# A change to a kernel

A Trainium2 kernel in Tile. Each change is traced through the code before it is run; then its result is given, and at the end why.

## The inputs

From the reference program:

~~~python
D_MODEL = 2048
BATCH = 1
SEQ = 256
DEPTH = 1
CTX_LEN = 256
GRID_W = 64
D_CONV = D_MODEL // 2
CONV_WIDTH = 31
CONV_PAD = (CONV_WIDTH - 1) // 2
D_HGRN = D_MODEL // 2
HGRN_HEAD_DIM = 128
HGRN_HEADS = D_HGRN // HGRN_HEAD_DIM
HGRN_CHUNK = 64
D_FF = 4 * D_MODEL
N_MOD = 6
EPS = 1e-6
D_IN = 5 * D_HGRN + 2 * D_CONV + 2 * D_MODEL
kernel_name = 'hybrid_conformer_hgrn2_diffusion_block'
_drawn_inputs = setup_inputs
def setup_inputs(seed: int = 0) -> dict:
    key = jax.random.key(seed)
    ks = jax.random.split(key, 24)
    f32 = jnp.float32
    def nrm(k, shape, scale):
        return jax.random.normal(k, shape, f32) * scale
    def gain(k, shape):
        return 1.0 + 0.05 * jax.random.normal(k, shape, f32)
    return {
        'x': nrm(ks[0], (BATCH, SEQ, D_MODEL), 1.0),
        'c': nrm(ks[1], (BATCH, D_MODEL), 1.0),
        'ctx': nrm(ks[2], (BATCH, CTX_LEN, D_MODEL), 1.0),
        'c_ctx': nrm(ks[3], (D_MODEL,), 1.0),
        'w_mod': nrm(ks[4], (DEPTH, D_MODEL, N_MOD * D_MODEL), 0.5 * D_MODEL ** -0.5),
        'b_mod': nrm(ks[5], (DEPTH, N_MOD * D_MODEL), 0.02),
        'norm_pre_mix': gain(ks[6], (DEPTH, D_MODEL)),
        'norm_post_mix': gain(ks[7], (DEPTH, D_MODEL)),
        'norm_pre_mlp': gain(ks[8], (DEPTH, D_MODEL)),
        'norm_post_mlp': gain(ks[9], (DEPTH, D_MODEL)),
        'w_in': nrm(ks[10], (DEPTH, D_MODEL, D_IN), D_MODEL ** -0.5),
        'conv_dw_w': nrm(ks[11], (DEPTH, CONV_WIDTH, D_CONV), CONV_WIDTH ** -0.5),
        'conv_dw_b': nrm(ks[12], (DEPTH, D_CONV), 0.02),
        'conv_ln_g': gain(ks[13], (DEPTH, D_CONV)),
        'conv_ln_b': nrm(ks[14], (DEPTH, D_CONV), 0.02),
        'conv_pw_w': nrm(ks[15], (DEPTH, D_CONV, D_MODEL), D_CONV ** -0.5),
        'hgrn_lb_logits': nrm(ks[16], (2, DEPTH + 1, D_HGRN), 0.5),
        'hgrn_norm_g': gain(ks[17], (DEPTH, D_HGRN)),
        'hgrn_out_w': nrm(ks[18], (DEPTH, D_HGRN, D_MODEL), D_HGRN ** -0.5),
        'w_out': nrm(ks[19], (DEPTH, D_MODEL, D_MODEL), D_MODEL ** -0.5),
        'mlp_w1': nrm(ks[20], (DEPTH, D_MODEL, D_FF), D_MODEL ** -0.5),
        'mlp_w2': nrm(ks[21], (DEPTH, D_FF, D_MODEL), D_FF ** -0.5),
    }
def setup_inputs(seed=0):
    import zlib
    import numpy as np
    out = dict(_drawn_inputs(seed))
    spreads = {}
    factors = {'ctx': 5.557,
     'c_ctx': 6.981,
     'norm_pre_mix': 3.022,
     'norm_post_mix': 3.584,
     'norm_pre_mlp': 3.554,
     'norm_post_mlp': 3.82,
     'conv_dw_b': 20.792,
     'conv_ln_g': 23.655,
     'conv_ln_b': 61.48,
     'hgrn_lb_logits': 6.371,
     'hgrn_norm_g': 5.442}
    for name, (base, spread) in spreads.items():
        noise = np.random.default_rng([zlib.crc32(name.encode()), seed]).standard_normal(out[name].shape)
        drawn = base * np.exp(spread * noise) if base else spread * noise
        out[name] = __import__('jax').numpy.asarray(drawn.astype(out[name].dtype))
    for name, factor in factors.items():
        out[name] = (out[name] * factor).astype(out[name].dtype)
    return out
~~~

## The kernel

This version passes the check below. Parts that the changes do not touch are left out, as marked.

~~~python
import collections
from contextlib import ExitStack
import numpy as np
import concourse.bass as bass
import concourse.tile as tile
from concourse import mybir
F32 = mybir.dt.float32
F32R = mybir.dt.float32r
I32 = mybir.dt.int32
U8 = mybir.dt.uint8
AF = mybir.ActivationFunctionType
ALU = mybir.AluOpType
P = 128
T = 256
D = 2048
KT = D // P
DH = 1024
NH = 8
CW = 31
PAD = 15
GW = 64
ROWS = T // GW
# ... lines 23 to 29 stand in the diff
         ("dww", 8 * CW), ("dwb", 8), ("lng", 8), ("lnb", 8), ("lbl", 32), ("hng", 8), ("ident", 128), ("sel", 2)]
_OFF = {}
_o = 0
for _n, _w in _PACK:
# ... lines 34 to 40 stand in the diff
        self.items = []
        self.done = 0
        self.ready = collections.deque()
    def add(self, ap):
        self.items.append((ap, None))
    def add_gemv(self, ap, fn):
        self.items.append((ap, fn))
    def prepare(self):
        ap, fn = self.items[self.done]
# ... lines 50 to 56 stand in the diff
            return
        hi = kn.wp.tile([P, TW], F32R, name="whi", tag="whi", bufs=AHEAD)
        lo = kn.wp.tile([P, TW], F32R, name="wlo", tag="wlo", bufs=AHEAD)
        nc.scalar.activation(out=hi, in_=raw, func=AF.Copy)
        nc.vector.tensor_tensor(lo, raw, hi.bitcast(F32), op=ALU.subtract)
        self.ready.append((hi, lo))
    def next(self):
        while len(self.ready) < AHEAD and self.done < len(self.items):
            self.prepare()
        while self.done < len(self.items) and self.items[self.done][1] is not None:
            self.prepare()
        return self.ready.popleft()
class Kernel:
    def __init__(self, ctx, tc, a, out):
# ... lines 71 to 74 left out
        self.wp = ctx.enter_context(tc.tile_pool(name="wp", bufs=1))
        self.pg = ctx.enter_context(tc.tile_pool(name="pg", bufs=1))
        self.sp = ctx.enter_context(tc.tile_pool(name="sp", bufs=1))
        self.cp = ctx.enter_context(tc.tile_pool(name="cp", bufs=1))
        self.ps = ctx.enter_context(tc.tile_pool(name="ps", bufs=1, space=bass.MemoryType.PSUM))
        self.bg = collections.deque()
        self.credit = 0.0
    def push(self, gen):
        self.bg.append(gen)
        return gen
    def step(self):
# ... lines 86 to 89 left out
    def pump(self, us):
        self.credit = min(self.credit + us, 6.0)
        while self.bg and self.credit > 0:
            self.step()
    def finish(self, gen):
        while gen in self.bg:
            self.step()
        self.credit = max(self.credit, -3.0)
    def page(self, dt, name):
        return self.pg.tile([P, PAGE], dt, name=name, tag="page", bufs=NPAGE)
    def acc(self):
        return self.ps.tile([P, 512], F32, name="acc", tag="acc", bufs=4)
    def misc(self):
# ... lines 103 to 111 stand in the diff
    def pages(self, n, dt, name):
        return [self.page(dt, f"{name}{j}") for j in range(n)]
    def split(self, src, hi, lo):
        self.nc.scalar.activation(out=hi, in_=src, func=AF.Copy)
        self.nc.vector.tensor_tensor(lo, src, hi.bitcast(F32), op=ALU.subtract)
# ... lines 117 to 121 left out
    def blocks(self, n, x, nk, evac, us, group=2):
        for b0 in range(0, n, group):
            acc = self.acc()
            for j in range(group):
                o = acc[:, j * T:(j + 1) * T]
                for h in range(nk // 8):
                    hi, lo = self.stream.next()
                    for k8 in range(8):
                        k = 8 * h + k8
                        s = slice(k8 * P, (k8 + 1) * P)
                        self.mm3(o, (hi[:, s], lo[:, s]), x(k), k == 0, k == nk - 1)
                    if h < nk // 8 - 1 or j < group - 1:
# ... lines 134 to 146 stand in the diff
        v = self.v
        x2, c2 = self.pages(4, F32, "x"), self.pages(4, F32, "ctx")
        for src, dst in (("x", x2), ("ctx", c2)):
            for j in range(4):
                nc.gpsimd.dma_start(dst[j][:, :TW], a[src][:, j * TW:(j + 1) * TW])
        masks = self.cp.tile([P, 7 * P], U8, name="masks")
        mi = self.page(I32, "masks_in")[:, :7 * P]
        nc.gpsimd.dma_start(mi, a["masks"])
        nc.vector.tensor_copy(masks, mi)
        self.masks = masks.rearrange("p (l t) -> p l t", l=7)
        self.ones = self.cp.tile([P, P], F32, name="ones")
        nc.vector.memset(self.ones, 1.0)
        self.mean = self.cp.tile([P, P], F32, name="mean")
# ... lines 160 to 173 stand in the diff
        s4v = s4.rearrange("p (k f) -> p f k", f=4)
        for i in range(2):
            self.split(sc[:, i * 16:(i + 1) * 16], s4v[:, 2 * i, :], s4v[:, 2 * i + 1, :])
        lbl = v["lbl"].rearrange("p (d l h) -> p d l h", d=2, l=2)
        self.lb = self.cp.tile([P, 16], F32, name="lb")
        self.lbm = self.cp.tile([P, 16], F32, name="lbm")
        mx = self.cp.tile([P, 16], F32, name="lb_mx")
        e2 = self.cp.tile([P, 32], F32, name="lb_e")
# ... lines 182 to 184 left out
        for l in range(2):
            nc.vector.tensor_tensor(e2v[:, l], lbl[:, :, l, :], mxv, op=ALU.subtract)
        nc.scalar.activation(out=e2, in_=e2, func=AF.Exp)
        nc.vector.tensor_tensor(mx, e2[:, 0:16], e2[:, 16:32], op=ALU.add)
        nc.vector.reciprocal(out=mx, in_=mx)
# ... lines 190 to 198 stand in the diff
            for _ in range(n):
# ... lines 200 to 223 stand in the diff
                st.add(a[nm][b])
        for b in range(32):
            st.add(a["wo"][b])
        def w1(q):
            for b in range(32):
                st.add(a["w1"][q * 32 + b])
                if b % 2:
                    gemv(1)
        def w2(q):
            for b in range(32):
                st.add(a["w2"][q * 32 + b])
        w1(0); w1(1); w2(0); w1(2); w2(1); w1(3); w2(2); w2(3)
        assert not gq
        bc = lambda r, n: r.rearrange("p (o t) -> p o t", o=1).broadcast_to([P, n, T])
# ... lines 238 to 255 stand in the diff
        Bv = B.rearrange("p (i k) -> p i k", i=2)
        for ch in range(4):
            for which in (1, 0):
                ps = self.misc()
                for kq in range(8):
                    hi, lo = st.next()
                    for k2 in range(2):
                        k = 2 * kq + k2
# ... lines 264 to 268 left out
                nc.scalar.copy(out=row, in_=ps[0:4, :])
                pt = self.misc()
                for j in range(4):
                    nc.tensor.matmul(pt[:, 2 * j:2 * j + 2], row[:, j * P:(j + 1) * P], v["sel"][0:4, :], start=True, stop=True)
                dst = Av if which else Bv
                ks = slice(4 * ch, 4 * ch + 4)
                bm = v["bmod"][:, which * KT + 4 * ch:which * KT + 4 * ch + 4]
                for i in range(2):
# ... lines 277 to 314 stand in the diff
                    hi, lo = st.next()
                    for i, o in ((1, aC), (0, aL)):
                        for k8 in range(8):
                            k = 8 * hf + k8
# ... lines 319 to 389 stand in the diff
        uhv = []
        for u in uh:
            nc.gpsimd.memset(u[:, :2 * ROWS * RW], 0.0)
            uhv += [u[:, j * ROWS * RW:(j + 1) * ROWS * RW].rearrange("p (r w) -> p r w", r=ROWS) for j in range(2)]
        uvv = uv[:, :4 * T].rearrange("p (b t) -> p b t", b=4)
        def ev_cv(b, acc):
            sg = self.at(cgp, b, 2)
            if b < 4:
                for j in range(2):
                    nc.vector.tensor_tensor(uhv[b + j][:, :, PAD:PAD + GW], acc[:, j * T:(j + 1) * T].rearrange("p (r w) -> p r w", r=ROWS),
                                            sg[:, j * T:(j + 1) * T].rearrange("p (r w) -> p r w", r=ROWS), op=ALU.mult)
            else:
                nc.vector.tensor_tensor(uvv[:, b - 4:b - 2, :], acc.rearrange("p (b t) -> p b t", b=2), sg.rearrange("p (b t) -> p b t", b=2), op=ALU.mult)
# ... lines 403 to 432 stand in the diff
            z, y = self.at(gp[0], b, 2), self.at(gp[1], b, 2)
            nc.vector.tensor_tensor(y, acc, y, op=ALU.mult)
            nc.vector.tensor_tensor(z, z, y, op=ALU.add)
            self.split(z, self.at(zh, b, 2), self.at(zl, b, 2))
        rx = lambda k: (self.at(self.rh, k), self.at(self.rl, k))
        self.blocks(16, rx, 8, ev_ho, 1.4)
        xr = self.pages(4, F32, "xr")
# ... lines 440 to 443 left out
        def sum_sq(acc, src, first):
            sq = self.small(512, "sq2")
            nc.scalar.activation(out=sq, in_=src, func=AF.Square)
            if first:
                nc.vector.tensor_copy(acc, sq)
            else:
                nc.vector.tensor_tensor(acc, acc, sq, op=ALU.add)
        def total(acc):
            ms = self.misc()
# ... lines 453 to 459 stand in the diff
            sum_sq(ss, acc, b == 0)
        zx = lambda k: (self.at(zh, k), self.at(zl, k))
        self.blocks(16, zx, KT, ev_wo, 1.4)
        mv = self.modv.rearrange("p (i k) -> p i k", k=KT)
        gag = self.cp.tile([P, KT], F32, name="gag")
        nc.vector.tensor_tensor(gag, mv[:, 2], v["g_qm"], op=ALU.mult)
        A2 = self.cp.tile([P, KT], F32, name="A2")
        nc.vector.scalar_tensor_tensor(A2, mv[:, 4], 1.0, v["g_pl"], op0=ALU.add, op1=ALU.mult)
        rs = total(ss)
# ... lines 469 to 477 left out
        rs = total(ss2)
# ... lines 479 to 490 left out
        def up(q):
            uh_, ul_ = [], []
            hid[q] = (uh_, ul_)
            def ev(b, acc):
                if b % PB == 0:
                    uh_.append(self.page(F32R, "hidh"))
                    ul_.append(self.page(F32R, "hidl"))
                r = self.small(512, "relu")
                nc.scalar.activation(out=r, in_=acc, func=AF.Relu)
                sq = self.small(512, "rsq")
                nc.scalar.activation(out=sq, in_=r, func=AF.Square)
                self.split(sq, self.at(uh_, b, 2), self.at(ul_, b, 2))
            self.blocks(16, h2x, KT, ev, 1.4)
        def down(q):
            uh_, ul_ = hid[q]
            def ev(b, acc):
                y = self.at(y2, b, 2)
                if q == 0:
                    nc.scalar.copy(out=y, in_=acc)
                    return
                nc.vector.tensor_tensor(y, acc, y, op=ALU.add)
                if q == 3:
                    sum_sq(ss3, y, b == 0)
                    for i in range(2):
                        yi = self.at(y2, b + i)
                        nc.vector.tensor_scalar(out=yi, in0=yi, scalar1=gag2[:, b + i:b + i + 1], scalar2=None, op0=ALU.mult)
            ux = lambda k: (self.at(uh_, k), self.at(ul_, k))
            self.blocks(16, ux, KT, ev, 1.4)
        up(0); up(1); down(0); up(2); down(1); up(3); down(2)
        gag2 = self.cp.tile([P, KT], F32, name="gag2")
        nc.vector.tensor_tensor(gag2, mv[:, 5], v["g_ql"], op=ALU.mult)
        down(3)
        rs = total(ss3)
        for b in range(0, KT, 2):
            y = self.at(y2, b, 2)
            nc.vector.tensor_tensor(kt_(y), kt_(y), bc(rs, 2), op=ALU.mult)
            nc.vector.tensor_tensor(y, y, self.at(xr, b, 2), op=ALU.add)
            nc.sync.dma_start(self.out[:, b * T:(b + 2) * T], y)
    def gemv(self, raw, i, k, h):
        nc = self.nc
        if k == 0:
            self.accv = self.page(F32, "gacc")
        acc = self.accv[:, :TW]
        s = self.sc[:, k:k + 1]
        if k == 0:
            nc.vector.tensor_scalar(out=acc, in0=raw, scalar1=s, scalar2=None, op0=ALU.mult)
        else:
            nc.vector.scalar_tensor_tensor(acc, raw, s, acc, op0=ALU.mult, op1=ALU.add)
        if k == KT - 1:
            ps = self.misc()
            for j in range(8):
# ... lines 542 to 677 stand in the diff
        dww = v["dww"].rearrange("p (b w) -> p b w", b=8)
        for b in range(8):
            o = self.at(y, b).rearrange("p (r w) -> p r w", r=ROWS)
            bias = v["dwb"][:, b:b + 1]
            if b < 4:
                nc.vector.tensor_scalar(out=o, in0=uhv[b][:, :, PAD:PAD + GW], scalar1=dww[:, b, PAD:PAD + 1], scalar2=bias, op0=ALU.mult, op1=ALU.add)
# ... lines 684 to 708 left out
        mu = self.small(T, "lnmu")
        nc.scalar.copy(out=mu, in_=m[:, :T])
        for j in range(2):
            nc.vector.tensor_tensor(kt_(y[j]), kt_(y[j]), bc(mu), op=ALU.subtract)
        yield 2.2
        sq = self.pages(2, F32, "lnsq")
        for j in range(2):
# ... lines 716 to 722 stand in the diff
        for b in range(8):
            o = self.at(y, b)
            nc.vector.tensor_scalar(out=o, in0=o, scalar1=v["lng"][:, b:b + 1], scalar2=v["lnb"][:, b:b + 1], op0=ALU.mult, op1=ALU.add)
        yield 1.6
# ... lines 727 to 737 stand in the diff
_IN = [("pack", (P, NPACK), F32), ("x", (P, KT * T), F32), ("ctx", (P, KT * T), F32), ("masks", (P, 7 * P), I32),
       ("wm0", (64, P, TW), F32), ("wm1", (128, P, TW), F32), ("wi0", (16, P, TW), F32), ("wi1", (160, P, TW), F32),
       ("wpw", (16, P, TW), F32), ("who", (16, P, TW), F32), ("wo", (32, P, TW), F32), ("w1", (128, P, TW), F32), ("w2", (128, P, TW), F32)]
def _masks():
# ... lines 742 to 750 stand in the diff
           hgrn_out_w, w_out, mlp_w1, mlp_w2):
    import concourse.bacc as bacc
    from concourse.bass_utils import run_bass_kernel_spmd
    f = lambda v: np.ascontiguousarray(np.asarray(v))
    cols = lambda v: f(v).reshape(-1, P).T
    def cb(w):
        w = f(w)
        kt, n = w.shape[0] // P, w.shape[1] // P
# ... lines 759 to 772 left out
    wm, wi, w2 = f(w_mod)[0], f(w_in)[0], f(mlp_w2)[0]
# ... lines 774 to 797 left out
~~~

## The check

Each version is built for the chip and then run in the instruction-level simulator with its race detector on. The run must end, and the outputs must be finite and agree with the reference within bounds. A version can fail by a data race, a semaphore race, a deadlock, NaN or inf, wrong values, a read of memory that it has not written, or a refusal by the build. The simulator fills memory that was never written with NaN and refuses most reads of bytes that still belong to an earlier tile. Tile gives a tile its slot at its first write; tiles of one tag take their slots in the order in which the code first writes them, while other ready work may be reordered; a deadlock over slots is found when the kernel is built.

## Change 1, to the kernel above

~~~diff
--- before.py
+++ after.py
@@ -23,7 +23,7 @@
 EPS = 1e-6
 TW = 1024
 PAGE = 1032
-NPAGE = 34
+NPAGE = 29
 AHEAD = 3
 PB = 4
 _PACK = [("c", 16), ("cc", 16), ("bmod", 96), ("g_pm", 16), ("g_qm", 16), ("g_pl", 16), ("g_ql", 16),
@@ -34,7 +34,7 @@
     _OFF[_n] = (_o, _w)
     _o += _w
 NPACK = _o
-LEVELS = (128, 64, 32, 16, 8, 4, 2, 1)
+LEVELS = (1, 2, 4, 8, 16, 32, 64)
 class Stream:
     def __init__(self, kn):
         self.kn = kn
@@ -50,7 +50,7 @@
         self.done += 1
         kn = self.kn
         nc = kn.nc
-        raw = kn.wp.tile([P, TW], F32, name="raw", tag="raw", bufs=4)
+        raw = kn.wp.tile([P, TW], F32, name="raw", tag="raw", bufs=5)
         nc.sync.dma_start(raw, ap)
         if fn is not None:
             fn(raw)
@@ -103,9 +103,9 @@
         return self.ps.tile([P, 512], F32, name="misc", tag="misc", bufs=4)
     def small(self, n, name):
         if n <= T:
-            return self.sp.tile([P, T], F32, name=name, tag="t1", bufs=5)[:, :n]
-        if n <= 520:
-            return self.sp.tile([P, 520], F32, name=name, tag="t2", bufs=8)[:, :n]
+            return self.sp.tile([P, T], F32, name=name, tag="t1", bufs=8)[:, :n]
+        if n <= 512:
+            return self.sp.tile([P, 512], F32, name=name, tag="t2", bufs=8)[:, :n]
         return self.page(F32, name)[:, :n]
     def at(self, pages, b, n=1):
         return pages[b // PB][:, (b % PB) * T:(b % PB + n) * T]
@@ -134,13 +134,12 @@
                         self.pump(us)
             evac(b0, acc)
             self.pump(us)
-    def rstd(self, ms, n, out, bufs_scale):
+    def rstd(self, ms, out, scale):
         nc = self.nc
-        nc.scalar.activation(out=out, in_=ms, func=AF.Ln, scale=bufs_scale, bias=self.eps)
-        nc.scalar.activation(out=out, in_=out, func=AF.Exp, scale=-0.5)
+        nc.scalar.activation(out=out, in_=ms, func=AF.Sqrt, scale=scale, bias=self.eps)
+        nc.vector.reciprocal(out=out, in_=out)
     def run(self):
         nc, a = self.nc, self.a
-        nc.scalar.preload_act_table_set("natural_log_exp_and_others")
         pack = self.cp.tile([P, NPACK], F32, name="pack")
         nc.sync.dma_start(pack, a["pack"])
         self.v = {n: pack[:, o:o + w] for n, (o, w) in _OFF.items()}
@@ -160,14 +159,10 @@
         nc.vector.memset(self.mean, 1.0 / DH)
         self.eps = self.cp.tile([P, 1], F32, name="eps")
         nc.vector.memset(self.eps, EPS)
-        self.zero = self.cp.tile([P, T], F32, name="zero")
-        nc.vector.memset(self.zero, 0.0)
         self.modv = self.cp.tile([P, 6 * KT], F32, name="modv")
         cc = pack[:, 0:32]
         sc = self.cp.tile([P, 32], F32, name="silu_c")
-        nc.scalar.activation(out=sc, in_=cc, func=AF.Exp, scale=-1.0)
-        nc.vector.tensor_scalar(out=sc, in0=sc, scalar1=1.0, scalar2=None, op0=ALU.add)
-        nc.vector.reciprocal(out=sc, in_=sc)
+        nc.scalar.activation(out=sc, in_=cc, func=AF.Sigmoid)
         nc.vector.tensor_tensor(sc, sc, cc, op=ALU.mult)
         self.sc = sc
         s4 = self.cp.tile([P, KT * 4], F32R, name="s4")
@@ -190,9 +185,12 @@
         nc.vector.tensor_tensor(self.lb, e2[:, 0:16], mx, op=ALU.mult)
         nc.vector.tensor_scalar(out=self.lbm, in0=self.lb, scalar1=-1.0, scalar2=1.0, op0=ALU.mult, op1=ALU.add)
         st = self.stream = Stream(self)
-        for c in (4, 0, 5, 1, 6, 2, 7, 3):
-            for kq in range(8):
-                st.add(a["wm0"][c * 8 + kq])
+        for c in range(4):
+            for which in (4, 0):
+                for kq in range(8):
+                    st.add(a["wm0"][(which + c) * 8 + kq])
+            for j in range(2):
+                st.add(a["wi0"][2 * c + j])
         gem = [(i, k, h) for i in range(4) for h in range(2) for k in range(KT)]
         gq = collections.deque(gem)
         def gemv(n):
@@ -200,24 +198,25 @@
                 if gq:
                     i, k, h = gq.popleft()
                     st.add_gemv(a["wm1"][(i * KT + k) * 2 + h], lambda raw, i=i, k=k, h=h: self.gemv(raw, i, k, h))
-        for j in range(16):
-            st.add(a["wi0"][j])
         def w_in(b):
             for h in range(2):
                 st.add(a["wi1"][2 * b + h])
-        for h in range(8):
+        def w_forget(h):
             for b in (h, 8 + h):
                 w_in(b)
                 gemv(4)
         for b in range(16, 32):
             w_in(b)
             gemv(1)
-        for b in range(40, 48):
+        for h in range(4):
+            w_forget(h)
+        for j in range(8, 16):
+            st.add(a["wi0"][j])
+        for h in range(4, 8):
+            w_forget(h)
+        for b in [*range(40, 48), *range(32, 40), *range(48, 80)]:
             w_in(b)
-            gemv(1)
-        for b in [*range(32, 40), *range(48, 80)]:
-            w_in(b)
-            if b % 5 < 1:
+            if b % 3 < 1:
                 gemv(1)
         for nm in ("wpw", "who"):
             for b in range(16):
@@ -238,18 +237,21 @@
         xn = []
         for nm, pg in (("x", x2), ("ctx", c2)):
             ms = self.misc()
-            for k in range(KT):
-                sq = self.small(T, "sq")
-                nc.scalar.activation(out=sq, in_=self.at(pg, k), func=AF.Square)
-                nc.tensor.matmul(ms[:, :T], self.ones, sq, start=(k == 0), stop=(k == KT - 1))
+            for j in range(4):
+                sq = self.page(F32, "sq")
+                nc.scalar.activation(out=sq[:, :TW], in_=pg[j][:, :TW], func=AF.Square)
+                for k in range(PB):
+                    nc.tensor.matmul(ms[:, :T], self.ones, sq[:, k * T:(k + 1) * T], start=(j + k == 0), stop=(j * PB + k == KT - 1))
             rs = self.small(T, "rs")
-            self.rstd(ms[:, :T], T, rs, 1.0 / D)
+            self.rstd(ms[:, :T], rs, 1.0 / D)
             for j in range(4):
                 xv = pg[j][:, :TW].rearrange("p (k t) -> p k t", t=T)
                 nc.vector.tensor_tensor(xv, xv, bc(rs, PB), op=ALU.mult)
             xn.append(pg)
         hh = [self.pages(4, F32R, f"h{i}") for i in range(2)]
         hl = [self.pages(4, F32R, f"l{i}") for i in range(2)]
+        def hx(i):
+            return lambda k: (self.at(hh[i], k), self.at(hl[i], k))
         A = self.cp.tile([P, 2 * KT], F32, name="A")
         Av = A.rearrange("p (i k) -> p i k", i=2)
         B = self.cp.tile([P, 2 * KT], F32, name="B")
@@ -277,38 +279,38 @@
                     nc.vector.tensor_tensor(dst[:, i, ks], pt[:, 0:8].rearrange("p (j i) -> p i j", i=2)[:, i], bm, op=ALU.add)
                     if which:
                         nc.vector.scalar_tensor_tensor(dst[:, i, ks], dst[:, i, ks], 1.0, v["g_pm"][:, ks], op0=ALU.add, op1=ALU.mult)
-            for i in (1, 0):
+            for i in (0, 1):
                 for k in range(4 * ch, 4 * ch + 4):
                     s = self.at(xn[i], k)
                     nc.vector.tensor_scalar(out=s, in0=s, scalar1=Av[:, i, k:k + 1], scalar2=Bv[:, i, k:k + 1], op0=ALU.mult, op1=ALU.add)
                 self.split(xn[i][ch][:, :TW], hh[i][ch][:, :TW], hl[i][ch][:, :TW])
-        def hx(i):
-            return lambda k: (self.at(hh[i], k), self.at(hl[i], k))
-        hlat, hctx = hx(0), hx(1)
-        self.vp = [self.pages(2, F32, f"v{i}") for i in range(2)]
-        for ch in range(2):
-            accs = [self.acc() for _ in range(4)]
-            for kq in range(8):
-                hi, lo = st.next()
-                for k2 in range(2):
-                    k = 2 * kq + k2
-                    s = slice(k2 * 512, (k2 + 1) * 512)
-                    for i in range(2):
-                        xh, xl = hx(i)(k)
-                        for tb in range(2):
-                            ts_ = slice(tb * P, (tb + 1) * P)
-                            o = accs[2 * i + tb]
-                            nc.tensor.matmul(o, xh[:, ts_], hi[:, s], start=(k == 0), stop=False)
-                            nc.tensor.matmul(o, xh[:, ts_], lo[:, s], start=False, stop=False)
-                            nc.tensor.matmul(o, xl[:, ts_], hi[:, s], start=False, stop=(k == KT - 1))
-                self.pump(3.0)
-            for i in range(2):
-                for tb in range(2):
-                    nc.scalar.copy(out=self.vp[i][tb][:, ch * 512:ch * 512 + 512], in_=accs[2 * i + tb])
-        self.pk = [None] * 4
-        self.S = self.pages(2, F32, "S")
-        gates = []
+            if ch == 0:
+                values = self.values(0, hx)
+            next(values)
+        self.hx = hx
+        hlat = hx(0)
+        for _ in values:
+            pass
+        self.qp = self.pages(2, F32, "q")
+        self.sg = self.pages(2, F32, "silu_g")
+        def ev_q(b, acc):
+            sg = self.small(512, "sg")
+            nc.scalar.activation(out=sg, in_=acc, func=AF.Sigmoid)
+            nc.vector.scalar_tensor_tensor(self.at(self.qp, b, 2), acc, P ** -0.5, sg, op0=ALU.mult, op1=ALU.mult)
+        def ev_g(b, acc):
+            sg = self.small(512, "sg")
+            nc.scalar.activation(out=sg, in_=acc, func=AF.Sigmoid)
+            for j in range(2):
+                s = slice(j * T, (j + 1) * T)
+                nc.vector.scalar_tensor_tensor(self.at(self.sg, b + j), acc[:, s], v["hng"][:, b + j:b + j + 1], sg[:, s], op0=ALU.mult, op1=ALU.mult)
+        self.blocks(8, hlat, KT, ev_q, 1.4)
+        self.blocks(8, hlat, KT, ev_g, 1.4)
+        self.on, self.oms = [], []
+        heads = []
         for h in range(NH):
+            if h == 4:
+                for _ in self.values(1, hx):
+                    self.pump(3.0)
             aL, aC = self.acc(), self.acc()
             for d in range(2):
                 for hf in range(2):
@@ -319,71 +321,18 @@
                             s = slice(k8 * P, (k8 + 1) * P)
                             self.mm3(o[:, d * T:(d + 1) * T], (hi[:, s], lo[:, s]), hx(i)(k), k == 0, k == KT - 1)
                     if (d, hf) != (1, 1):
-                        self.pump(2.6)
-            e = self.small(4 * T, "fg")
-            ev = e.rearrange("p (d i t) -> p d i t", d=2, i=2)
-            for i, o in ((1, aC), (0, aL)):
-                nc.scalar.activation(out=ev[:, :, i, :], in_=o.rearrange("p (d t) -> p d t", d=2), func=AF.Exp, scale=-1.0)
-            gates.append(self.push(self.forget(h, e)))
-            self.pump(2.6)
-        self.qp = self.pages(2, F32, "q")
-        qg = []
-        def silu_from(acc, dst, fin):
-            raw = self.small(512, "sraw")
-            e = self.small(512, "sexp")
-            nc.scalar.activation(out=e, in_=acc, func=AF.Exp, scale=-1.0)
-            nc.scalar.copy(out=raw, in_=acc)
-            nc.vector.tensor_scalar(out=e, in0=e, scalar1=1.0, scalar2=None, op0=ALU.add)
-            yield 0.4
-            nc.vector.reciprocal(out=e, in_=e)
-            yield 3.3
-            fin(raw, e)
-            yield 0.7
-        def ev_q(b, acc):
-            dst = self.at(self.qp, b, 2)
-            g = silu_from(acc, dst, lambda raw, e: nc.vector.scalar_tensor_tensor(dst, raw, P ** -0.5, e, op0=ALU.mult, op1=ALU.mult))
-            next(g)
-            qg.append(self.push(g))
-        self.blocks(8, hlat, KT, ev_q, 1.4)
-        for g in gates:
-            self.finish(g)
-        self.sg = self.pages(2, F32, "silu_g")
-        self.rh, self.rl = [], []
-        for g in qg:
-            self.finish(g)
-        hgen = [self.heads(hp) for hp in range(4)]
-        self.hq = collections.deque(hgen)
-        def ev_g(b, acc):
-            dst = self.at(self.sg, b, 2)
-            def fin(raw, e):
-                for j in range(2):
-                    s = slice(j * T, (j + 1) * T)
-                    nc.vector.scalar_tensor_tensor(dst[:, s], raw[:, s], v["hng"][:, b + j:b + j + 1], e[:, s], op0=ALU.mult, op1=ALU.mult)
-            g = silu_from(acc, dst, fin)
-            next(g)
-            self.bg.appendleft(g)
-            sgg.append(g)
-        sgg = []
-        for g in hgen[:2]:
-            self.push(g)
-        self.blocks(8, hlat, KT, ev_g, 1.4)
-        for g in hgen[2:]:
-            self.push(g)
+                        self.pump(3.4)
+            e = self.page(F32, "fg")
+            nc.scalar.activation(out=e[:, T:3 * T], in_=aL, func=AF.Sigmoid)
+            nc.scalar.activation(out=e[:, :TW].rearrange("p (i t) -> p i t", t=T)[:, 0::3, :], in_=aC.rearrange("p (d t) -> p d t", d=2), func=AF.Sigmoid)
+            heads.append(self.push(self.head(h, e, self.vp)))
+            if h % 4 == 3:
+                heads.append(self.push(self.readout(h // 4)))
+            self.pump(3.4)
         cgp = self.pages(2, F32, "cg")
-        cgg = []
         def ev_cg(b, acc):
-            dst = self.at(cgp, b, 2)
-            nc.scalar.activation(out=dst, in_=acc, func=AF.Exp, scale=-1.0)
-            def g():
-                nc.vector.tensor_scalar(out=dst, in0=dst, scalar1=1.0, scalar2=None, op0=ALU.add)
-                nc.vector.reciprocal(out=dst, in_=dst)
-                yield 3.7
-            gg = g()
-            self.bg.appendleft(gg)
-            cgg.append(gg)
+            nc.scalar.activation(out=self.at(cgp, b, 2), in_=acc, func=AF.Sigmoid)
         self.blocks(8, hlat, KT, ev_cg, 1.4)
-        for g in cgg:
-            self.finish(g)
         uh = self.pages(2, F32, "uh")
         uv = self.page(F32, "uv")
         RW = GW + 2 * PAD
@@ -403,30 +352,21 @@
         self.blocks(8, hlat, KT, ev_cv, 1.4)
         conv = self.push(self.conv(uhv, uvv))
         gp = [[], []]
-        gate = [[], []]
         def ev_gate(i):
             def ev(b, acc):
                 if b % PB == 0:
                     gp[i].append(self.page(F32, "gate"))
-                dst = self.at(gp[i], b, 2)
-                nc.scalar.activation(out=dst, in_=acc, func=AF.Exp, scale=-1.0)
-                def g():
-                    nc.vector.tensor_scalar(out=dst, in0=dst, scalar1=1.0, scalar2=None, op0=ALU.add)
-                    nc.vector.reciprocal(out=dst, in_=dst)
-                    yield 3.7
-                gate[i].append(self.push(g()))
+                nc.scalar.activation(out=self.at(gp[i], b, 2), in_=acc, func=AF.Sigmoid)
             return ev
         self.blocks(16, hlat, KT, ev_gate(0), 1.4)
         self.blocks(16, hlat, KT, ev_gate(1), 1.4)
         self.finish(conv)
-        for g in gate[0]:
-            self.finish(g)
         def ev_pw(b, acc):
             z = self.at(gp[0], b, 2)
             nc.vector.tensor_tensor(z, acc, z, op=ALU.mult)
         cx = lambda k: (self.at(self.ch, k), self.at(self.cl, k))
         self.blocks(16, cx, 8, ev_pw, 1.4)
-        for g in hgen + gate[1]:
+        for g in heads:
             self.finish(g)
         zh, zl = self.pages(4, F32R, "zh"), self.pages(4, F32R, "zl")
         def ev_ho(b, acc):
@@ -453,7 +393,7 @@
             for j in range(2):
                 nc.tensor.matmul(ms[:, :T], self.ones, acc[:, j * T:(j + 1) * T], start=(j == 0), stop=(j == 1))
             r = self.small(T, "rs")
-            self.rstd(ms[:, :T], T, r, 1.0 / D)
+            self.rstd(ms[:, :T], r, 1.0 / D)
             return r
         def ev_wo(b, acc):
             nc.scalar.copy(out=self.at(yp, b, 2), in_=acc)
@@ -542,136 +482,130 @@
                 nc.tensor.matmul(ps[:, j:j + 1], acc[:, j * P:(j + 1) * P], self.ones[:, 0:1], start=True, stop=True)
             o = (2 + i) * KT + 8 * h
             nc.vector.tensor_tensor(self.modv[:, o:o + 8], ps[:, 0:8], self.v["bmod"][:, o:o + 8], op=ALU.add)
-    def forget(self, h, e):
+    def values(self, ch, hx):
         nc = self.nc
-        hp, hi = h // 2, h % 2
-        if self.pk[hp] is None:
-            self.pk[hp] = (self.page(F32, f"sum{hp}"), self.page(F32, f"k{hp}"))
-            nc.vector.memset(self.pk[hp][0][:, :4 * 257].rearrange("p (j t) -> p j t", j=4)[:, :, 0:1], 0.0)
-        pv, kv = self.pkv(hp)
-        ev = e.rearrange("p (d i t) -> p d i t", d=2, i=2)
-        nc.vector.tensor_scalar(out=e, in0=e, scalar1=1.0, scalar2=None, op0=ALU.add)
-        yield 0.6
+        accs = [self.acc() for _ in range(4)]
+        for kq in range(8):
+            hi, lo = self.stream.next()
+            for k2 in range(2):
+                k = 2 * kq + k2
+                s = slice(k2 * 512, (k2 + 1) * 512)
+                for i in range(2):
+                    xh, xl = hx(i)(k)
+                    for tb in range(2):
+                        ts_ = slice(tb * P, (tb + 1) * P)
+                        o = accs[2 * i + tb]
+                        nc.tensor.matmul(o, xh[:, ts_], hi[:, s], start=(k == 0), stop=False)
+                        nc.tensor.matmul(o, xh[:, ts_], lo[:, s], start=False, stop=False)
+                        nc.tensor.matmul(o, xl[:, ts_], hi[:, s], start=False, stop=(k == KT - 1))
+            if kq % 2:
+                if kq == 7:
+                    self.vp = self.pages(2, F32, f"v{ch}")
+                    for i in range(2):
+                        for tb in range(2):
+                            nc.scalar.copy(out=self.vp[i][:, tb * 512:(tb + 1) * 512], in_=accs[2 * i + tb])
+                yield
+    def head(self, h, e, vp):
+        nc = self.nc
+        ev = e[:, :TW].rearrange("p (i t) -> p i t", t=T)
         for d in range(2):
-            s = e[:, d * 512:(d + 1) * 512]
-            nc.vector.reciprocal(out=s, in_=s)
-            yield 3.3
+            s = e[:, 2 * d * T:2 * (d + 1) * T]
             nc.vector.tensor_scalar(out=s, in0=s, scalar1=self.lbm[:, 8 * d + h:8 * d + h + 1], scalar2=self.lb[:, 8 * d + h:8 * d + h + 1],
                                     op0=ALU.mult, op1=ALU.add)
-            yield 0.4
-        lf = self.small(4 * T, "lf")
-        lfv = lf.rearrange("p (d i t) -> p d i t", d=2, i=2)
-        nc.scalar.activation(out=lf, in_=e, func=AF.Ln)
-        kc = self.small(2 * T, "kc")
-        kcv = kc.rearrange("p (d t) -> p d t", d=2)
-        nc.scalar.activation(out=kcv, in_=ev[:, :, 1, :], func=AF.Copy, scale=-1.0, bias=1.0)
-        nc.scalar.activation(out=kv[:, :, hi, :], in_=ev[:, :, 0, :], func=AF.Copy, scale=-1.0, bias=1.0)
-        pc = self.small(2 * 257, "pc")
-        pcv = pc.rearrange("p (d t) -> p d t", d=2)
-        nc.vector.memset(pcv[:, :, 0:1], 0.0)
-        for d in range(2):
-            nc.vector.tensor_tensor_scan(pcv[:, d, 1:257], lfv[:, d, 1, :], self.zero, 0.0, op0=ALU.add, op1=ALU.add)
-            nc.vector.tensor_tensor_scan(pv[:, d, hi, 1:257], lfv[:, d, 0, :], self.zero, 0.0, op0=ALU.add, op1=ALU.add)
-            yield 1.2
-        ec = self.small(2 * T, "ec")
-        nc.scalar.activation(out=ec[:, 0:T], in_=pcv[:, 0, 1:257], func=AF.Exp, scale=-1.0, bias=pcv[:, 0, 256:257])
-        nc.scalar.activation(out=ec[:, T:2 * T], in_=pcv[:, 1, 0:256], func=AF.Exp)
-        nc.vector.tensor_tensor(ec, ec, kc, op=ALU.mult)
+        yield 0.7
+        x6 = self.sp.tile([P, 6 * T], F32, name="x6", tag="x6", bufs=2)
+        nc.scalar.activation(out=x6[:, 0:2 * T], in_=e[:, 0:2 * T], func=AF.Copy, scale=-1.0, bias=1.0)
+        nc.scalar.activation(out=x6[:, 4 * T:6 * T], in_=e[:, 2 * T:4 * T], func=AF.Copy, scale=-1.0, bias=1.0)
+        q = self.at(self.qp, h)
+        nc.vector.tensor_tensor(x6[:, 2 * T:4 * T].rearrange("p (i t) -> p i t", t=T), ev[:, 2:0:-1, :],
+                                q.rearrange("p (o t) -> p o t", o=1).broadcast_to([P, 2, T]), op=ALU.mult)
+        ks = self.small(T, "ksum")
+        nc.vector.tensor_tensor(ks, x6[:, T:2 * T], x6[:, 4 * T:5 * T], op=ALU.add)
+        yield 1.0
+        sc = self.small(512, "sc")
+        sc4 = sc.rearrange("p (c t) -> p c t", c=4)
+        def halves(o, step, n, m):
+            return bass.AP(x6.tensor, x6.offset + o, [x6.ap[0], [2 * m, n // (2 * m)], [step + m, 2], [1, m]])
+        for n, m in enumerate((0, 1, 2, 4, 8, 16, 32, 64, 128)):
+            ps = self.misc()
+            if 0 < m < 128:
+                left = self.small(T, "left")
+                nc.scalar.copy(out=left.rearrange("p (n s m) -> p n s m", s=2, m=m), in_=halves(T, 3 * T, T, m))
+            for b in range(2):
+                if m == 0:
+                    w, r = ks[:, b * P:(b + 1) * P], q[:, b * P:(b + 1) * P]
+                elif m < 128:
+                    w, r = left[:, b * P:(b + 1) * P], halves(2 * T + b * P, T, P, m)
+                else:
+                    w = x6[:, T:T + P] if b == 0 else x6[:, 4 * T + P:5 * T]
+                    r = x6[:, 3 * T + P:4 * T] if b == 0 else x6[:, 2 * T:2 * T + P]
+                nc.tensor.matmul(ps[:, b * P:(b + 1) * P], w, r, start=True, stop=True)
+            pv = ps[:, :T].rearrange("p (b t) -> p b t", b=2)
+            if m == 0:
+                nc.scalar.copy(out=sc4[:, 0::3, :], in_=pv)
+            elif m == 128:
+                nc.scalar.copy(out=sc4[:, 1:3, :], in_=pv)
+            else:
+                nc.vector.copy_predicated(sc4[:, 0::3, :], self.masks[:, n - 1:n, :].broadcast_to([P, 2, P]), pv)
+            if m == 0:
+                yield 0.1
+                continue
+            lo = x6[:, 0:3 * T].rearrange("p (n w) -> p n w", w=2 * m)[:, :, 0:m]
+            hi = x6[:, 3 * T:6 * T].rearrange("p (n w) -> p n w", w=2 * m)[:, :, m:2 * m]
+            d = e[:, 0:4 * T].rearrange("p (n w) -> p n w", w=2 * m)
+            nb = 3 * T // (2 * m)
+            no = T // (2 * m)
+            nc.vector.tensor_tensor(lo, lo, d[:, 0:nb, m:m + 1].broadcast_to([P, nb, m]), op=ALU.mult)
+            nc.vector.tensor_tensor(hi, hi, d[:, no:no + nb, 0:1].broadcast_to([P, nb, m]), op=ALU.mult)
+            if m < 128:
+                nc.vector.tensor_tensor(d[:, :, 0:1], d[:, :, 0:1], d[:, :, m:m + 1], op=ALU.mult)
+            yield 1.6
         pt = self.misc()
-        for j in range(4):
-            nc.tensor.transpose(out=pt[:, j * P:(j + 1) * P], in_=ec[:, j * P:(j + 1) * P], identity=self.v["ident"])
-        kt = self.small(2 * T, "kt")
+        for j, o in enumerate((0, P, 5 * T, 5 * T + P)):
+            nc.tensor.transpose(out=pt[:, j * P:(j + 1) * P], in_=x6[:, o:o + P], identity=self.v["ident"])
+        kt = self.small(512, "kt")
         nc.scalar.copy(out=kt, in_=pt)
+        c = (h % 4) * P
         ps = self.misc()
         for d in range(2):
             for tb in range(2):
                 nc.tensor.matmul(ps[:, d * P:(d + 1) * P], kt[:, (2 * d + tb) * P:(2 * d + tb + 1) * P],
-                                 self.vp[1][tb][:, h * P:(h + 1) * P], start=(tb == 0), stop=(tb == 1))
-        nc.scalar.copy(out=self.at(self.S, h), in_=ps[:, 0:2 * P])
-        yield 0.6
-    def pkv(self, hp):
-        s, k = self.pk[hp]
-        return (s[:, :4 * 257].rearrange("p (d h t) -> p d h t", d=2, h=2),
-                k[:, :4 * T].rearrange("p (d h t) -> p d h t", d=2, h=2))
-    def heads(self, hp):
+                                 vp[1][:, tb * 512 + c:tb * 512 + c + P], start=(tb == 0), stop=(tb == 1))
+        st = self.small(T, "state")
+        nc.scalar.copy(out=st, in_=ps[:, 0:T])
+        yield 0.1
+        po = self.misc()
+        o = po[:, :T]
+        for d in range(2):
+            nc.tensor.matmul(o, st[:, d * P:(d + 1) * P], x6[:, (3 - d) * T:(4 - d) * T], start=(d == 0), stop=False)
+        for sb in range(2):
+            nc.tensor.matmul(o, vp[0][:, sb * 512 + c:sb * 512 + c + P], sc[:, sb * T:(sb + 1) * T], start=False, stop=(sb == 1))
+        if h % PB == 0:
+            self.on.append(self.page(F32, "o"))
+            self.oms.append(self.page(F32, "oms"))
+        nc.scalar.copy(out=self.at(self.on, h), in_=o)
+        sq = self.small(T, "osq")
+        nc.scalar.activation(out=sq, in_=o, func=AF.Square)
+        ms = self.misc()
+        nc.tensor.matmul(ms[:, :T], self.ones, sq, start=True, stop=True)
+        nc.scalar.copy(out=self.at(self.oms, h), in_=ms[:, :T])
+        yield 0.1
+    def readout(self, j):
         nc = self.nc
-        pv, kv = self.pkv(hp)
-        q = self.at(self.qp, 2 * hp, 2)
-        sc = self.small(4 * 512 // 2, "sc")
-        sc4 = sc.rearrange("p (h c t) -> p h c t", h=2, c=4)
-        for m in LEVELS:
-            x = self.small(4 * T, "lr")
-            xv = x.rearrange("p (w h n s m) -> p w h n s m", w=2, h=2, s=2, m=m)
-            n = T // (2 * m)
-            lo0 = pv[:, :, :, 0:256].rearrange("p d h (n s m) -> p d h n s m", s=2, m=m)
-            hi1 = pv[:, :, :, 1:257].rearrange("p d h (n s m) -> p d h n s m", s=2, m=m)
-            bnd = [lo0[:, d, :, :, 1, 0:1].broadcast_to([P, 2, n, m]) for d in range(2)]
-            nc.vector.tensor_tensor(xv[:, 0, :, :, 0, :], bnd[0], hi1[:, 0, :, :, 0, :], op=ALU.subtract)
-            nc.vector.tensor_tensor(xv[:, 0, :, :, 1, :], lo0[:, 1, :, :, 1, :], bnd[1], op=ALU.subtract)
-            nc.vector.tensor_tensor(xv[:, 1, :, :, 0, :], bnd[1], lo0[:, 1, :, :, 0, :], op=ALU.subtract)
-            nc.vector.tensor_tensor(xv[:, 1, :, :, 1, :], hi1[:, 0, :, :, 1, :], bnd[0], op=ALU.subtract)
-            yield 1.4
-            nc.scalar.activation(out=x, in_=x, func=AF.Exp)
-            kn = kv.rearrange("p d h (n s m) -> p d h n s m", s=2, m=m)
-            for s in range(2):
-                nc.vector.tensor_tensor(xv[:, 0, :, :, s, :], xv[:, 0, :, :, s, :], kn[:, s, :, :, s, :], op=ALU.mult)
-            nc.vector.tensor_tensor(x[:, 512:], x[:, 512:], q, op=ALU.mult)
-            yield 1.3
-            self.scores(x[:, :512], x[:, 512:], sc4, m)
-            yield 0.6
-        ksum = self.small(512, "ksum")
-        ksv = ksum.rearrange("p (h t) -> p h t", h=2)
-        nc.vector.tensor_tensor(ksv, kv[:, 0], kv[:, 1], op=ALU.add)
-        self.scores(ksum, q, sc4, 0)
-        qe = self.small(4 * T, "qe")
-        qv = qe.rearrange("p (d h t) -> p d h t", d=2, h=2)
-        nc.scalar.activation(out=qv[:, 0], in_=pv[:, 0, :, 1:257], func=AF.Exp)
-        for h in range(2):
-            nc.scalar.activation(out=qv[:, 1, h, :], in_=pv[:, 1, h, 0:256], func=AF.Exp, scale=-1.0, bias=pv[:, 1, h, 256:257])
-        for d in range(2):
-            nc.vector.tensor_tensor(qe[:, d * 512:(d + 1) * 512], qe[:, d * 512:(d + 1) * 512], q, op=ALU.mult)
-        yield 2.4
-        po = self.misc()
-        for h in range(2):
-            hd = 2 * hp + h
-            o = po[:, h * T:(h + 1) * T]
-            for d in range(2):
-                nc.tensor.matmul(o, self.at(self.S, hd)[:, d * P:(d + 1) * P], qv[:, d, h, :], start=(d == 0), stop=False)
-            for sb in range(2):
-                nc.tensor.matmul(o, self.vp[0][sb][:, hd * P:(hd + 1) * P], sc[:, h * 512 + sb * 256:h * 512 + (sb + 1) * 256],
-                                 start=False, stop=(sb == 1))
-        sq = self.small(512, "sq2")
-        nc.scalar.activation(out=sq, in_=po, func=AF.Square)
-        ms = self.misc()
-        nc.tensor.matmul(ms, self.ones, sq, start=True, stop=True)
-        rs = self.small(512, "rs2")
-        self.rstd(ms, 512, rs, 1.0 / P)
-        nc.vector.tensor_tensor(rs, po, rs, op=ALU.mult)
-        nc.vector.tensor_tensor(rs, rs, self.at(self.sg, 2 * hp, 2), op=ALU.mult)
-        yield 1.3
-        if hp % 2 == 0:
-            self.rh.append(self.page(F32R, "rh"))
-            self.rl.append(self.page(F32R, "rl"))
-        self.split(rs, self.at(self.rh, 2 * hp, 2), self.at(self.rl, 2 * hp, 2))
-        yield 0.6
-    def scores(self, left, right, sc4, m):
-        nc = self.nc
-        ps = self.misc()
-        for h in range(2):
-            for b in range(2):
-                tb = 1 - b if m == 128 else b
-                nc.tensor.matmul(ps[:, (2 * h + b) * P:(2 * h + b + 1) * P], left[:, h * T + b * P:h * T + (b + 1) * P],
-                                 right[:, h * T + tb * P:h * T + (tb + 1) * P], start=True, stop=True)
-        pv = ps.rearrange("p (h b t) -> p h b t", h=2, b=2)
-        if m == 128:
-            nc.scalar.copy(out=sc4[:, :, 1:3, :], in_=pv)
-        elif m == 64:
-            nc.scalar.copy(out=sc4[:, :, 0::3, :], in_=pv)
-        else:
-            l = {32: 0, 16: 1, 8: 2, 4: 3, 2: 4, 1: 5, 0: 6}[m]
-            for h in range(2):
-                mk = self.masks[:, l:l + 1, :].broadcast_to([P, 2, P])
-                nc.vector.copy_predicated(sc4[:, h, 0::3, :], mk, pv[:, h])
+        o, ms = self.on[j][:, :TW], self.oms[j][:, :TW]
+        nc.scalar.activation(out=ms, in_=ms, func=AF.Sqrt, scale=1.0 / P, bias=self.eps)
+        for i in range(2):
+            s = ms[:, i * 512:(i + 1) * 512]
+            nc.vector.reciprocal(out=s, in_=s)
+            yield 3.3
+        nc.vector.tensor_tensor(o, o, ms, op=ALU.mult)
+        yield 1.1
+        nc.vector.tensor_tensor(o, o, self.sg[j][:, :TW], op=ALU.mult)
+        yield 1.1
+        if j == 0:
+            self.rh, self.rl = self.pages(2, F32R, "rh"), self.pages(2, F32R, "rl")
+        self.split(o, self.rh[j][:, :TW], self.rl[j][:, :TW])
+        yield 1.1
     def conv(self, uhv, uvv):
         nc, v = self.nc, self.v
         y = self.pages(2, F32, "conv")
@@ -716,7 +650,7 @@
             nc.scalar.activation(out=sq[j][:, :TW], in_=y[j][:, :TW], func=AF.Square)
         m = mean(sq)
         yield 2.2
-        self.rstd(m[:, :T], T, mu, 1.0)
+        self.rstd(m[:, :T], mu, 1.0)
         for j in range(2):
             nc.vector.tensor_tensor(kt_(y[j]), kt_(y[j]), bc(mu), op=ALU.mult)
         yield 2.2
@@ -727,11 +661,7 @@
         self.ch, self.cl = self.pages(2, F32R, "convh"), self.pages(2, F32R, "convl")
         for b in range(0, 8, 2):
             o, e = self.at(y, b, 2), self.at(sq, b, 2)
-            nc.vector.tensor_scalar(out=e, in0=o, scalar1=-80.0, scalar2=None, op0=ALU.max)
-            nc.scalar.activation(out=e, in_=e, func=AF.Exp, scale=-1.0)
-            nc.vector.tensor_scalar(out=e, in0=e, scalar1=1.0, scalar2=None, op0=ALU.add)
-            nc.vector.reciprocal(out=e, in_=e)
-            yield 3.7
+            nc.scalar.activation(out=e, in_=o, func=AF.Sigmoid)
             nc.vector.tensor_tensor(o, o, e, op=ALU.mult)
             self.split(o, self.at(self.ch, b, 2), self.at(self.cl, b, 2))
             yield 1.2
@@ -742,9 +672,8 @@
     i = np.arange(P)
     s, t = i[:, None], i[None, :]
     out = []
-    for m in LEVELS[2:]:
+    for m in LEVELS:
         out.append((s // (2 * m) == t // (2 * m)) & (s // m != t // m))
-    out.append(s == t)
     return np.concatenate([o.astype(np.int32) for o in out], axis=1)
 def kernel(x, c, ctx, c_ctx, w_mod, b_mod, norm_pre_mix, norm_post_mix, norm_pre_mlp, norm_post_mlp,
            w_in, conv_dw_w, conv_dw_b, conv_ln_g, conv_ln_b, conv_pw_w, hgrn_lb_logits, hgrn_norm_g,
~~~

### Trace

1. Hunks in order.
 - `NPAGE = 34` becomes 29: slots of tag `page` (1032 fp32, 4128 B each).
 - `LEVELS` becomes seven block sizes, 1 to 64; `raw` goes from 4 to 5 bufs.
 - `small`: `t1` 5 to 8 bufs, `t2` 520 to 512 wide.
 - `rstd`: Ln/Exp becomes Sqrt then `reciprocal`; the table preload and `zero` go; silu uses Sigmoid.
 - Stream order: wi0 interleaved with wm0, then q and g weights, forget weights, second half of wi0.
 - Norm: whole-page `sq`; `values` becomes a generator fed per `ch`; q and g move before the forget gates.
 - The forget loop writes page `e` (C0, L0, L1, C1) and pushes `head` and `readout`.
 - cg, gates and conv use Sigmoid directly.
 - `forget`/`heads`/`scores` are replaced by `head` (`x6`, 6T wide, bufs 2), `readout` and `values`.
 - `_masks` loops over all of `LEVELS`.

2. Stream order. Per `c` the queue holds 8 items of wm0[4+c], 8 of wm0[c], then wi0[2c], wi0[2c+1]. The consumer at `ch` takes 8 for `which`=1, 8 for `which`=0, then `next(values)` takes two. First trip wi0[0..1], last wi0[6..7]. Then `range(16, 32)` serves q and g, four `w_forget`, wi0[8..15] for `values(1, hx)` at `h == 4`, four more. Orders agree.

3. `values(0)` at `ch` reads k = 4ch..4ch+3, and page `ch` of `hh`/`hl` is split just above. Its four `acc` tiles span all `ch`, but the loop between takes `self.misc()`, so four acc bufs suffice. On kq = 7 `vp` is written with token block `tb` at `tb * 512`; `head` reads `tb * 512 + c` with c = (h % 4)·128. Consistent.

4. Is the recurrence still the same? `x6` holds kC0, kL0, q·f1, q·f0, kL1, kC1. At m = 1, `halves(T, 3 * T, T, m)` takes kL0 at even and kL1 at odd positions; the right side takes q·f1 at even and q·f0 at odd. For s=0, t=1 the score is kL0[0]·q[1]·f0[1], as wanted. Then `lo` (segments 0–2) is multiplied by upper-half totals of C0, L0, L1, and `hi` (segments 3–5) by lower-half totals of L0, L1, C1. At m = 64 `d` has 8 blocks, nb = 6, no = 2. At m = 128, nb = 3, no = 1, ending at 4. Masks `n - 1` run 0 to 6, seven written. The largest `halves` address is 5T − 1, inside 6T. The full m = 0 copy writes every diagonal-block byte before predication, and m = 128 writes the other two blocks. The arithmetic closes.

5. Can values go bad? Products of gates in (0,1) can underflow to zero, not overflow. Sqrt has `bias=self.eps`, so the reciprocal sees a positive number. The Sigmoid in conv needs no clamp. Finite.

6. PSUM in `head`: `o` and `ms` are separate misc tiles; the group on `o` opens with `start=(d == 0)` and no other group shares that bank. Two `start=True` matmuls in one `ps` bank touch disjoint columns and neither accumulates, so the bit clearing described in the Trainium skill's PSUM page costs nothing.

7. Pages in the head phase. A head yields 14.8, a loop trip pumps 13.6, so a backlog of about two `e` pages builds. Taking `step` (left out) to run the oldest generator, the tightest point is `e` of h = 6: hh/hl 16, vp 2, qp 1, sg 1, gacc 1, rh/rl 4, on/oms 2, e 2, which is 29. That just fits 29 slots.

8. Conv phase: hlat 8, gacc 1, rh/rl 4, y 2, sq 2, ch/cl 4, gates up to 8: 29 at worst on the printed lines. It fits too.

9. The MLP is untouched by the diff but shares the reduced tag. Order: `up(0); up(1); down(0); up(2)`. Each `up` appends `hidh` and `hidl` on `b % PB == 0`, b = 0, 4, 8, 12: 8 pages. After `up(1)`, 16 are live, since `down(0)` has not read hid[0]. `xr` is 4 pages, live until the final add. `h2x` must supply hi and lo for 16 k of 256 columns, 8 pages' worth, live until `up(3)`. That is 28. `down(0)` then writes `y2`, 16 × 256 columns, 4 pages' worth: 32 in all.

10. The definitions of h2 and `y2` are left out. Could either live outside the page tag? In the old version pages took 34·4128 = 140352 B, raw 16384, whi/wlo 24576, t1 5120, t2 16640: 203072, before `cp` (pack alone is 2568, `zero` 1024). The usable space is about 208 KiB = 212992 B. Under 10 KiB remain, while `y2` needs 16384 B and h2 32768 B. Neither fits outside. Nor can `y2` alias `xr` (both are operands of the last add), h2 (read in `up(3)`) or the hidden pages. So 32 pages must be live; 34 slots allowed it, 29 do not.

11. Does PSUM absorb the shortage? With 28 held, `y2` page 0 takes slot 29 and holds b = 0..3. The evac at b = 4 needs a new page. Accumulators for b = 4, 6, 8, 10 fill the four `acc` bufs; b = 12 waits for an acc that only the evacs of these four free, and they all write `y2` pages 1 and 2, which have no slot. hid[0] is released only after b = 14's matmuls. `up(2)` comes later in both the acc and page orders, so h2 cannot be released. If `y2` reuses already live pages, the same shortage strikes earlier, in `up(1)`'s hidden pages. The wait is a closed cycle.

12. New operand forms (`ev[:, 2:0:-1, :]`, the hand-built `bass.AP`) stay in bounds with dim 0 as the partition; the Trainium skill does not say whether the builder accepts them, a smaller risk. The new SBUF sum is 119712 + 20480 + 24576 + 8192 + 16384 + 12288 = 201632 B plus a `cp` of roughly 6 KB, which fits.

13. Weighing: the new attention traces correctly and its pages just fit. The MLP's 32 live pages against 29 slots block on every schedule, so the forecast is a slot deadlock found at the build.

Verdict before the run: it deadlocks (chance of passing: 16 in 100).

### Result

The version deadlocked.

~~~text
DeadlockException: Deadlock detected!
Tile y21_10805 (needed by I-13336, InstTensorCopy from kernel.py::449) is waiting for a slot of tag 'page' of pool 'pg' (bufs=29); all of that tag's slots are held by h2h0_10748, h2h1_10749, h2h2_10750, h2h3_10751, h2l0_10752, h2l1_10753, h2l2_10754, h2l3_10755, hidh_10936, hidh_11204, hidh_11472, hidh_11740, hidh_12019, hidh_12287, hidh_12555, hidh_12823, hidl_10937, hidl_11205, hidl_11473, hidl_11741, hidl_12020, hidl_12288, hidl_12556, hidl_12824, xr0_9666, xr1_9667, xr2_9668, xr3_9669, y20_10804.
Tile acc_13703 (needed by I-13710, InstMatmult from kernel.py::119) is waiting for a slot of tag 'acc' (without tag= or offset=, a tile's tag is its name) of pool 'ps' (bufs=4); all of that tag's slots are held by acc_13215, acc_13337, acc_13459, acc_13581.
Tile whi_13736 (needed by I-13738, InstActivation from kernel.py::60) is waiting for a slot of tag 'whi' (without tag= or offset=, a tile's tag is its name) of pool 'wp' (bufs=3); all of that tag's slots are held by whi_13644, whi_13674, whi_13706.
Tile raw_13886 (needed by I-13887, InstDMACopy from kernel.py::54) is waiting for a slot of tag 'raw' (without tag= or offset=, a tile's tag is its name) of pool 'wp' (bufs=5); all of that tag's slots are held by raw_13734, raw_13764, raw_13794, raw_13826, raw_13856.
If the tiles on a line above must be live at the same time, raise bufs= for their tag or give some of them another tag.
  line 722, in kernel: with tile.TileContext(nc) as tc, ExitStack() as ctx_:
~~~

## Trying a fix

Steps 9 to 11 found it: y21_10805 waits while 8 h2, 16 hid, 4 xr and y20_10804 hold all 29 slots of NPAGE. Pairing each up with its down, in the stream too, keeps one hidden set live, whereas three more pages cost 12384 B of tight SBUF.

~~~diff
--- before.py
+++ after.py
@@ -232,5 +232,5 @@
             for b in range(32):
                 st.add(a["w2"][q * 32 + b])
-        w1(0); w1(1); w2(0); w1(2); w2(1); w1(3); w2(2); w2(3)
+        w1(0); w2(0); w1(1); w2(1); w1(2); w2(2); w1(3); w2(3)
         assert not gq
         bc = lambda r, n: r.rearrange("p (o t) -> p o t", o=1).broadcast_to([P, n, T])
@@ -457,5 +457,5 @@
             ux = lambda k: (self.at(uh_, k), self.at(ul_, k))
             self.blocks(16, ux, KT, ev, 1.4)
-        up(0); up(1); down(0); up(2); down(1); up(3); down(2)
+        up(0); down(0); up(1); down(1); up(2); down(2); up(3)
         gag2 = self.cp.tile([P, KT], F32, name="gag2")
         nc.vector.tensor_tensor(gag2, mv[:, 5], v["g_ql"], op=ALU.mult)
~~~

Live pages fall to 8 h2, 8 hidden, 4 xr and 4 y2, plus one gacc: 25 of 29. Stream and consumer orders match, and the last 32 gemv items drain within w1(0) and w1(1), before gag2 reads modv. SBUF is unchanged. What remains is a value fault in the rewritten attention that the deadlock hid, though its arithmetic traces correctly. Chance of passing: 83 in 100.

The patched version passed the check.

The run confirms the patched order under the check; the patched version was not run on a chip. It cures the fault for the check: in the code each hidden set is last read by its `down(q)` before the next `up` writes its own, so no two whole sets must be live together. It gives up queuing another `up` between `up(q)` and `down(q)`, and keeps the rest of the change. Raising `NPAGE` to 32 and taking the space from `raw` was another place, not tried.

## Why change 1 failed

Tiles that must be live together need that many `bufs` of their tag; the build's message states this. Before the change the same MLP order also needed 32 pages, and 34 slots had room for them. The smaller pool is safe once the weights are queued and used as `w1(q)`, `w2(q)` and `up(q)`, `down(q)`: the demand itself falls, so the check is not merely silenced.

On a chip. The build stops while the instructions are being ordered, so no program exists and nothing reaches a chip.

The trace in hindsight. The forecast was right, by the real cause; steps 9 to 11 decided it. Step 7 is false at "rh/rl 4": Tile gives a tile its slot at its first write, and at h = 6 only `rh[0]` and `rl[0]` can have been written, since `readout(1)`, which writes the other two, is pushed after h = 7. Its own list then comes to 27, not 29; the forecast does not change. Step 10 is false at "pack alone is 2568": the printed `_PACK` widths sum to 634 fp32 columns, which is 2536 B; its conclusion stands. The sums of steps 7 and 8 also rest on `step`, which is left out, and no count was printed for those phases. Step 10 inferred from space that h2 and `y2` are pages; the names in the message settle it. The doubt in step 12 over the new operand forms is settled by the patched version, which keeps them and passed.

To carry over. When a change lowers the `bufs` of a shared tag, recount the live tiles in every phase that uses it, including phases the diff does not touch, here the MLP's h2, two hidden sets, `xr` and `y2`.
